# A change to a kernel

A Trainium2 kernel in raw Bass. Each change is traced through the code before it is run; then its result is given, and at the end why.

## The inputs

From the reference program:

~~~python
D_MODEL = 1024
BATCH = 1
SEQ = 256
DEPTH = 1
CONV_CH = D_MODEL // 2
CONV_WIDTH = 31
DA_HEADS = 4
DA_HEAD_DIM = 64
DA_V_DIM = 2 * DA_HEAD_DIM
ATTN_W = DA_HEADS * DA_V_DIM
N_BRANCH = 2
COL_CONV = 2 * CONV_CH
COL_Q = DA_HEADS * 2 * DA_HEAD_DIM
COL_K = DA_HEADS * 2 * DA_HEAD_DIM
COL_V = ATTN_W
COL_GATE = N_BRANCH * D_MODEL
IN_COLS = COL_CONV + COL_Q + COL_K + COL_V + COL_GATE
N_GROUPS = 4
EXPERTS_PER_GROUP = 8
N_EXPERTS = N_GROUPS * EXPERTS_PER_GROUP
TOP_K_IN_GROUP = 2
D_EXPERT = D_MODEL // 2
Q_BLOCK = 128
ROW_BLOCK = 128
EPS = 1e-6
HEAD_DIM = 64
GROUP_WIDTH = D_MODEL // 4
MIX_WIDTH = 4 * GROUP_WIDTH
N_GROUP_HEADS = GROUP_WIDTH // HEAD_DIM
SHORT_CONV_K = 3
DSWA_CONFIGS = ((128, 1), (512, 4), (2048, 16))
POOL_WINDOWS = (2, 4, 8, 16)
POOL_GROUP = GROUP_WIDTH // len(POOL_WINDOWS)
ROPE_THETA = 500000.0
ROPE_DIM = HEAD_DIM // 4
MEM_LEN = 256
XA_HEADS = 4
XA_HEAD_DIM = D_MODEL // XA_HEADS
D_FF = ((8 * D_MODEL // 3 + 127) // 128) * 128
def setup_inputs(seed=0):
    out = dict(first_inputs(seed))
    for name, value in second_inputs(seed + 1).items():
        if name != "x":
            out[name + "_2"] = value
    return out
def setup_inputs(seed=0):
    import zlib
    import numpy as np
    out = dict(_drawn_inputs(seed))
    spreads = {}
    factors = {'conv_ln_b': 2.8,
     'lambda_q1': 3.451,
     'b_router_group': 3.178,
     'b_router_expert': 3.179,
     'g_mix_2': 3.519,
     'b_forget_2': 64.0,
     'pool_scale_2': 8.0,
     'g_xa_2': 8.0,
     'g_mem_2': 8.0,
     'g_ffn_2': 18.015}
    for name, (base, spread) in spreads.items():
        noise = np.random.default_rng([zlib.crc32(name.encode()), seed]).standard_normal(out[name].shape)
        drawn = base * np.exp(spread * noise) if base else spread * noise
        out[name] = __import__('jax').numpy.asarray(drawn.astype(out[name].dtype))
    for name, factor in factors.items():
        out[name] = (out[name] * factor).astype(out[name].dtype)
    return out
~~~

## The kernel

This version passes the check below. Parts that the changes do not touch are left out, as marked.

~~~python
from contextlib import ExitStack
import numpy as np
import concourse.bass as bass
from concourse import mybir
F32 = mybir.dt.float32
I32 = mybir.dt.int32
ALU = mybir.AluOpType
ACT = mybir.ActivationFunctionType
AX = mybir.AxisListType.X
P = 128
T = 256
D = 1024
DC = D // P
TT = T // P
CW = 31
NE, NG, EG = 32, 4, 8
CAP = 32
QUAD = P // CAP
QUADS = NE // QUAD
ROUNDS = T // CAP
FF = 2816
FC = FF // P
RING = 6
UW = DC * 512
EUNITS = 12
EPS = 1e-6
BIG = 1e30
PRE_UNITS = 13
POOLS = (2, 4, 8, 16)
LAM0 = 0.2
MAGIC = 12582912.0
TWO_PI = (6.28125, 0.0019340515136718750, 2 * np.pi - 6.28125 - 0.0019340515136718750)
def constants():
    cols, at, n = [], {}, 0
    def add(name, a):
        nonlocal n
        a = np.asarray(a, np.float32).reshape(P, -1)
        at[name] = (n, n + a.shape[1])
        cols.append(a)
        n += a.shape[1]
# ... lines 41 to 54 left out
    mult = sum(((d >= 0) & (d % dil == 0) & (d <= w)).astype(np.float32) for w, dil in ((128, 1), (512, 4), (2048, 16)))
# ... lines 56 to 65 left out
    add("iota", np.tile(np.arange(CAP), (P, 1)))
    add("round_start", np.tile(np.arange(ROUNDS) * CAP, (P, 1)))
    add("falling", np.tile(8.0 - np.arange(8), (P, 1)))
# ... lines 69 to 72 left out
PARAMS = [("g1", 8), ("taps", 4 * CW), ("conv_b", 4), ("ln_g", 4), ("ln_b", 4), ("q_g", 1), ("k_g", 1), ("sub_g", 1),
          ("g2", 8), ("w_r", DC * 36), ("b_r", 36), ("lam_q", 1), ("lam_k", 1), ("g_mix", 8), ("b_f", 1), ("w_sc", 6),
          ("w_pool", 256), ("pool_g", 2), ("g_xa", 8), ("g_mem", 8), ("g_ffn", 8), ("ff_taps", 2 * FC * 3), ("g_fin", 8)]
def param_places():
    at, n = {}, 0
    for name, w in PARAMS:
        at[name] = (n, n + w)
        n += w
    return at, n
# ... lines 82 to 108 left out
def two_blocks_kernel(nc, A, out, CAT):
    PAT, PW = param_places()
    PLACE = psum_plan()
    CWID = max(b for _, b in CAT.values())
    with ExitStack() as ctx:
        def sb(name, words, dt=F32):
            return ctx.enter_context(nc.sbuf_tensor(name, [P, words], dt))
        def sem(name):
            return ctx.enter_context(nc.semaphore(name))
# ... lines 118 to 126 left out
        mrg = sb("mrg", DC * T)
        pad = sb("pad", 4 * (T + CW - 1))
        att = sb("att", 16 * T)
        rs = sb("rs", 512)
        ms = sb("ms", 512)
        st = sb("st", 128)
        w_f = sb("w_f", DC * 4)
        count_i = sb("count_i", 1, I32)
        bank = [ctx.enter_context(nc.psum_tensor(f"bank{i}", [P, 512], F32)) for i in range(8)]
        def C(name, parts=slice(0, P)):
            a, b = CAT[name]
            return const[parts, a:b]
        def W(name, parts=slice(0, P)):
            a, b = PAT[name]
            return par[parts, a:b]
        def col(name, i, parts=slice(0, P)):
            a, _ = PAT[name]
            return par[parts, a + i:a + i + 1]
        def ch(t, i, n=1, w=T):
            v = t[:, i * w:(i + n) * w]
            return v if n == 1 else v.rearrange("p (c t) -> p c t", c=n)
        def flat(t, a, n):
            return t[:, a:a + n]
# ... lines 150 to 152 left out
        used = [sem(f"weights_used{i}") for i in range(RING)]
        landed_post = [sem(f"weights_landed_post{i}") for i in range(RING)]
        used_post = [sem(f"weights_used_post{i}") for i in range(RING)]
        names = """root const_in par_in x_in pos_in wf_in mem_in out_done dve_step act_step zeroed squares normed lam_in
                   lam_exp qk_ready s_max s_exp a_ready conved conv_dev conv_z conv_sig conv_out attn_out merged
                   logits pair_gap g_exp e_exp member rounds picked pick_step hid_step swt_full rows_full swt rows gate_sig
                   hidden hid_full hidT y_out comb_full added experts_done pos_f ang trig rope rows_zero f_abs f_exp
                   c_rows z_pool y_mix pads_zero up_conv up_sig up_act""".split()
        S = {n: sem(n) for n in names}
        count = {}
        def signal(ins, name, by=1):
            ins.then_inc(S[name], by)
            count[name] = count.get(name, 0) + by
            return count[name]
        def done(eng, ins, name):
            eng.wait_ge(S[name], signal(ins, name))
        def begin(pe, use):
            b, n = PLACE[use]
            if n > 1:
                pe.wait_ge(empty[b], n - 1)
            return bank[b]
        def filled(ins, use):
            ins.then_inc(full[PLACE[use][0]], 1)
        def arrive(eng, use):
            b, n = PLACE[use]
            eng.wait_ge(full[b], n)
            return bank[b]
        def emptied(ins, use):
            ins.then_inc(empty[PLACE[use][0]], 1)
        def copied(eng, use):
            b, n = PLACE[use]
            eng.wait_ge(empty[b], n)
# ... lines 185 to 198 left out
        def halves(w, i):
            return [w[:, :, 512 * i:512 * i + 512]]
# ... lines 201 to 203 left out
        FIRST_UP = len(post)
        post += [[w_up[:, :, a, 256 * i:256 * i + 256] for a in range(2)] for i in range(11)]
        FIRST_DN = len(post)
# ... lines 207 to 213 left out
        def pre_unit(pe, i):
            pe.wait_ge(landed[i % RING], 16 * (i // RING + 1))
            return ring[i % RING]
        def post_unit(pe, j):
            s = (PRE_UNITS + j) % RING
            pe.wait_ge(landed_post[s], parts_landed[j])
            return ring[s]
        def u512(slot):
            return slot[:, :].rearrange("p (k n) -> p k n", k=8)
        def u1024(slot):
            return slot[:, :].rearrange("p (k n) -> p k n", k=4)
        o = 0
        def carve(n):
            nonlocal o
            o += n
            return big[:, o - n:o]
# ... lines 230 to 239 left out
        h2tok = ch(att, 0, TT, D)
        NORMS = {n: 8 * i for i, n in enumerate(("n1", "n2", "nmix", "nxa", "nmem", "nffn", "nfin"))}
        SQUARES = {n: 2 * i for i, n in enumerate(("n1", "qn", "kn", "on", "var", "n2", "nmix", "nxa", "nmem", "nffn", "nfin"))}
        ROOTS = [(("n1", 0), T)] + [((k, i), 512) for k in ("qn", "kn", "on") for i in range(2)]
        ROOTS += [((k, 0), T) for k in ("var", "n2", "nmix", "nxa", "nmem", "nffn", "nfin")]
        ro = 0
        def small(*shape):
            nonlocal ro
            n = int(np.prod(shape))
            v = qko[:, ro:ro + n]
            ro += n
            if len(shape) == 1:
                return v
            names = "abc"[:len(shape)]
            return v.rearrange(f"p ({' '.join(names)}) -> p {' '.join(names)}", **dict(zip(names, shape)))
# ... lines 255 to 270 left out
        c_row, neg_c = (c_rows[:, T * i:T * i + T] for i in range(2))
        f_zero = qko[0:4, 2144 + 2 * T:2144 + 3 * T]
        qc_head = [ch(big, i) for i in (10, 11, 16, 17)]
        st_pos = ms[:, 0:T]
        pos_i = att[0:1, 3072:3072 + T].bitcast(I32)
        up_x = pad[:, 0:4 * (T + 2)].rearrange("p (c t) -> p c t", c=4)
        up_y, up_s = att[:, 0:1024], att[:, 1024:1536]
        block = ctx.enter_context(nc.Block())
        @block.sync
        def _(sp):
            sp.dma_start(const[:, :], A["const"]).then_inc(S["const_in"], 16)
            sp.dma_start(par[:, :], A["par"]).then_inc(S["par_in"], 16)
            for i, src in enumerate(pre):
                if i >= RING:
                    sp.wait_ge(used[i % RING], i // RING)
                dst = ring[i % RING][:, :].rearrange("p (k n) -> p k n", k=src.shape[1])
                sp.dma_start(dst, src).then_inc(landed[i % RING], 16)
            w_g = A["w_gate_e"][0].rearrange("(q j) (u p c) n -> q u p j (c n)", j=QUAD, c=2, p=P)
            w_u = A["w_up_e"][0].rearrange("(q j) (u p c) n -> q u p j (c n)", j=QUAD, c=2, p=P)
            w_d = A["w_down_e"][0].rearrange("(q j) (u p) n -> q u p j n", j=QUAD, p=P)
            def step(q, n):
                for u in range(EUNITS):
                    i = PRE_UNITS + u
                    s = i % RING
                    sp.wait_ge(used[s], n * (EUNITS // RING) + i // RING)
                    w = (w_g, w_u, w_d)[u // 4]
                    sp.dma_start(ring[s][:, :].rearrange("p (j n) -> p j n", j=QUAD),
                                 w[bass.ds(q, 1), u % 4].rearrange("q p j n -> p (q j) n")).then_inc(landed[s], 16)
            with sp.Fori(0, QUADS) as q:
                step(q, q)
            sp.wait_ge(S["rounds"], 1)
            steps = sp.value_load(count_i[0:1, 0:1], min_val=QUADS, max_val=QUADS * ROUNDS)
            with sp.If(steps > QUADS):
                with sp.Fori(QUADS, steps) as n:
                    step(n % QUADS, n)
            with sp.Else():
                pass
            for j, parts in enumerate(post):
                i = PRE_UNITS + j
                s = i % RING
                if j < RING:
                    sp.wait_ge(used[s], steps * (EUNITS // RING) + i // RING)
                else:
                    sp.wait_ge(used_post[s], j // RING)
                if len(parts) == 2:
                    both = ring[s][:, :].rearrange("p (k a n) -> p k a n", k=8, a=2)
                    for a in range(2):
                        sp.dma_start(both[:, :, a], parts[a]).then_inc(landed_post[s], 16)
                else:
                    kn, n = parts[0].shape[1], parts[0].shape[2]
                    dst = ring[s][:, 0:kn * n].rearrange("p (k n) -> p k n", k=kn)
                    sp.dma_start(dst, parts[0]).then_inc(landed_post[s], 16)
            for i in range(4):
                copied(sp, ("out", i))
            sp.dma_start(out[0].rearrange("(t p) d -> p t d", p=P), ch(att, 0, TT, D)).then_inc(S["out_done"], 16)
            sp.wait_ge(S["out_done"], 16)
        @block.gpsimd
        def _(pool):
            pool.memset(pad[:, :], 0.0).then_inc(S["zeroed"], 1)
            pool.wait_ge(S["const_in"], 16)
            for use, width in ROOTS:
                copied(pool, use)
                pool.tensor_tensor(rs[:, 0:width], ms[:, 0:width], C("neg_half").broadcast_to([P, width]),
                                   ALU.pow).then_inc(S["root"], 1)
        @block.tensor
        def _(pe):
            ident, ones = C("ident"), C("ones")
            freed = []
            def tell(mm):
                if freed:
                    mm.then_inc(freed.pop(0), 1)
            def norm_sum(use, src, n=8):
                b = begin(pe, use)
                for c in range(n):
                    if c % (n // 2) == 0:
                        pe.wait_ge(S["squares"], SQUARES[use[0]] + c // (n // 2) + 1)
                    mm = pe.matmul(b[:, 0:T], ones, src[:, c * T:c * T + T], start=(c == 0), stop=(c == n - 1))
                    if c < n - 1:
                        tell(mm)
                filled(mm, use)
            def linear(use, w, m, src, kn=8, at=0, norm=None, last=True):
                b = begin(pe, use) if at == 0 else bank[PLACE[use][0]]
                for k in range(kn):
                    if norm is not None:
                        pe.wait_ge(S["normed"], NORMS[norm] + k + 1)
                    mm = pe.matmul(b[:, at:at + T], w[:, k, P * m:P * m + P], src[:, k * T:k * T + T],
                                   start=(k == 0), stop=(k == kn - 1))
                    if k < kn - 1:
                        tell(mm)
                if last:
                    filled(mm, use)
            def values(use, w, t, n0, n, src):
                b = begin(pe, use)
                for k in range(8):
                    mm = pe.matmul(b[:, 0:n], src[:, k * T + P * t:k * T + P * t + P], w[:, k, n0:n0 + n],
                                   start=(k == 0), stop=(k == 7))
                    if k < 7:
                        tell(mm)
                filled(mm, use)
            def turn(use, parts):
                b = begin(pe, use)
                for at, src in parts:
                    mm = pe.transpose(b[:, at:at + P], src, ident)
                filled(mm, use)
            def scores(use, parts):
                b = begin(pe, use)
                for at, n, lhsT, rhs, first, last in parts:
                    mm = pe.matmul(b[:, at:at + n], lhsT, rhs, start=first, stop=last)
                filled(mm, use)
            pe.wait_ge(S["const_in"], 16)
            pe.wait_ge(S["x_in"], 16)
            xtok = ch(att, 0, TT, D)
            for i in range(4):
# ... lines 384 to 442 left out
            w = u1024(pre_unit(pe, 10))
            pe.wait_ge(S["attn_out"], 2)
            for m in range(8):
                linear(("ao", m), w, m, qko[:, 8 * T:12 * T], 4)
# ... lines 447 to 453 left out
            norm_sum(("n2", 0), sq)
            pe.wait_ge(S["normed"], NORMS["n2"] + 8)
            wr = W("w_r").rearrange("p (k n) -> p k n", k=DC)
            for t in range(TT):
# ... lines 458 to 473 left out
                copied(pe, use)
            pe.wait_ge(S["rounds"], 1)
            steps = pe.value_load(count_i[0:1, 0:1], min_val=QUADS, max_val=QUADS * ROUNDS)
            with pe.Fori(0, steps) as n:
                pe.wait_ge(S["picked"], n * 2 + 2)
                pe.wait_ge(S["added"], n * 4)
                for t in range(TT):
                    mm = pe.transpose(bank[4][:, t * P:t * P + P], wpick[:, t].rearrange("p j s -> p (j s)"), ident)
                mm.then_inc(S["swt_full"], 1)
                for k in range(DC):
# ... lines 484 to 487 left out
                    if k % 4 == 3:
                        mm.then_inc(S["rows_full"], 1)
                def unit(u):
                    i = PRE_UNITS + u
                    pe.wait_ge(landed[i % RING], n * (16 * EUNITS // RING) + 16 * (i // RING + 1))
                    return ring[i % RING], used[i % RING]
                pe.wait_ge(S["rows"], n * 2 + 2)
                pe.wait_ge(S["hidden"], n)
                for part in range(2):
                    for u in range(4):
                        slot, free = unit(4 * part + u)
# ... lines 499 to 502 left out
                                               xeT[:, 2 * u + c, CAP * j:CAP * j + CAP], w[:, j, c],
                                               start=(u == 0 and c == 0), stop=(u == 3 and c == 1))
                        mm.then_inc(free, 1)
                pe.wait_ge(S["hidden"], n + 1)
                for k in range(4):
                    mm = pe.transpose(bank[7][:, P * k:P * k + P], hid[:, P * k:P * k + P], ident)
                mm.then_inc(S["hid_full"], 1)
                pe.wait_ge(S["hidT"], n + 1)
                pe.wait_ge(S["y_out"], n * 2)
                for u in range(4):
                    slot, free = unit(8 + u)
                    w = slot[:, :].rearrange("p (j n) -> p j n", j=QUAD)
# ... lines 515 to 518 left out
                                           start=(u == 0), stop=(u == 3))
                    mm.then_inc(free, 1)
                pe.wait_ge(S["swt"], n + 1)
                pe.wait_ge(S["y_out"], n * 2 + 2)
                for m in range(DC):
                    mm = pe.matmul(bank[4 + m // 2][:, T * (m % 2):T * (m % 2) + T], y_e[:, P * m:P * m + P], swT,
                                   start=True, stop=True)
# ... lines 526 to 532 left out
            def post_free(j):
                freed.append(used_post[(PRE_UNITS + j) % RING])
# ... lines 535 to 558 left out
            b = begin(pe, ("f", 0))
            pe.wait_ge(S["wf_in"], 16)
            for k in range(8):
                mm = pe.matmul(b[0:4, 0:T], w_f[:, 4 * k:4 * k + 4], hT[:, k * T:k * T + T], start=(k == 0), stop=(k == 7))
# ... lines 563 to 589 left out
            def small_attention(name, base, first_item):
                for h in range(4):
                    pe.wait_ge(S["a_ready"], first_item + h + 1)
                    turn(("aT" + name, h), [(kt * T + t * P, att[:, base + 512 * h + T * t + kt * P:][:, 0:P])
                                            for t in range(TT) for kt in range(2)])
            def heads_out(name, v0, uses_v):
                for t in range(TT):
                    copied(pe, (uses_v, t))
                for h2 in range(2):
                    b = begin(pe, ("o" + name, h2))
                    for c in range(2):
                        h = 2 * h2 + c
                        copied(pe, ("aT" + name, h))
                        for kt in range(2):
                            mm = pe.matmul(b[64 * c:64 * c + 64, 0:T], vtok[:, 512 * kt + v0 + 64 * h:][:, 0:64],
                                           sq[:, 512 * h + T * kt:][:, 0:T], start=(kt == 0), stop=(kt == 1))
                    filled(mm, ("o" + name, h2))
# ... lines 607 to 686 left out
            norm_sum(("nfin", 0), sq)
            pe.wait_ge(S["normed"], NORMS["nfin"] + 8)
            for t in range(TT):
                for half in range(2):
                    turn(("out", 2 * t + half), [(c * P, hT[:, (4 * half + c) * T + t * P:][:, 0:P]) for c in range(4)])
        @block.scalar
        def _(act):
            act.dma_start(ch(att, 0, TT, D), A["x"][0].rearrange("(t p) d -> p t d", p=P)).then_inc(S["x_in"], 16)
            act.dma_start(w_f[:, :].rearrange("p (k n) -> p k n", k=DC), w_in2[:, :, 2304:2308]).then_inc(S["wf_in"], 16)
            def move(use, dst, src_n, func=ACT.Copy, scale=1.0, rows=slice(0, P)):
                b = arrive(act, use)
                emptied(act.activation(dst, b[rows, 0:src_n], func, scale=scale), use)
            def square(src, dst, words):
                for i in range(2):
                    h = words // 2
                    signal(act.activation(dst[:, i * h:i * h + h], src[:, i * h:i * h + h], ACT.Square), "squares")
            def exps(use, i, base, scale):
                act.wait_ge(S["s_max"], i + 1)
                s8 = 8 * (i % 8)
                for c in range(2):
                    e = att[:, base + c * T:base + c * T + T]
                    signal(act.activation(e, e, ACT.Exp, bias=st[:, s8 + 2 + c:s8 + 3 + c], scale=scale,
                                          accum_out=st[:, s8 + 4 + c:s8 + 5 + c]), "s_exp")
            for i in range(4):
                move(("xT", i), xT[:, 512 * i:512 * i + 512], 512)
            for i in range(4):
                copied(act, ("xT", i))
            square(xT, sq, DC * T)
            move(("lam", 0), st[:, 102:104], 2, ACT.Exp)
            for m in range(4):
                move(("cg", m), mrg[:, m * T:m * T + T], T, ACT.Sigmoid)
            for at, use in enumerate("qk"):
# ... lines 719 to 722 left out
                square(qko[:, 1024 * at:1024 * at + 1024], sq[:, 1024 * at:1024 * at + 1024], 1024)
            for t in range(TT):
                move(("v", t), vtok[:, 512 * t:512 * t + 512], 512)
            for i in range(8):
                exps("s1", i, 512 * i, 0.125)
            for m in range(16):
                move(("gt", m), big[:, m * T:m * T + T], T, ACT.Sigmoid)
# ... lines 730 to 733 left out
            for h in range(4):
                copied(act, ("o1", h))
            square(qko[:, 2048:3072], sq[:, 0:1024], 1024)
            act.wait_ge(S["conv_dev"], 1)
            square(big[:, 16 * T:20 * T], sq[:, 1024:2048], 1024)
            act.wait_ge(S["conv_z"], 4)
            signal(act.activation(sq[:, 1024:2048], big[:, 16 * T:20 * T], ACT.Sigmoid), "conv_sig")
            for m in range(8):
                copied(act, ("wo", m))
            square(xT, sq, DC * T)
            act.wait_ge(S["logits"], 1)
            signal(act.activation(g_gap, g_gap, ACT.Exp), "g_exp")
            for t in range(TT):
                for half in range(2):
                    move(("h2t", 2 * t + half), att[:, t * D + half * 512:t * D + half * 512 + 512], 512)
            act.dma_start(pos_i, A["positions_2"]).then_inc(S["pos_in"], 16)
            act.wait_ge(S["pair_gap"], 1)
            signal(act.activation(e_gap, e_gap, ACT.Exp), "e_exp")
            act.wait_ge(S["rounds"], 1)
            steps = act.value_load(count_i[0:1, 0:1], min_val=QUADS, max_val=QUADS * ROUNDS)
            with act.Fori(0, steps) as n:
                act.wait_ge(S["swt_full"], n + 1)
                act.activation(swT, bank[4][:, 0:T], ACT.Copy).then_inc(S["swt"], 1)
                for i in range(2):
                    act.wait_ge(S["rows_full"], n * 2 + i + 1)
                    act.activation(xeT[:, 4 * i:4 * i + 4].rearrange("p k s -> p (k s)"), bank[5 + i][:, :],
                                   ACT.Copy).then_inc(S["rows"], 1)
                i = PRE_UNITS + 3
# ... lines 762 to 767 left out
                for i in range(2):
                    act.activation(y_e[:, 512 * i:512 * i + 512], bank[2 + i][:, :], ACT.Copy).then_inc(S["y_out"], 1)
            act.wait_ge(S["experts_done"], 1)
            square(xT, sq, DC * T)
            act.wait_ge(S["ang"], 2)
            signal(act.activation(pad[:, 0:512], pad[:, 0:512], ACT.Sin), "trig")
            for m in range(6):
                move(("pa", m), big[:, m * T:m * T + T], T)
# ... lines 776 to 796 left out
                exps("sb", 8 + i, 512 * i, 0.125)
# ... lines 798 to 804 left out
            act.dma_start(att[:, 2048:4096].rearrange("p (t d) -> p t d", t=TT),
                          A["mem_2"][0].rearrange("(t p) d -> p t d", p=P)).then_inc(S["mem_in"], 16)
            for i in range(4):
                move(("mT", i), sq[:, 512 * i:512 * i + 512], 512)
            for m in range(8):
                copied(act, ("w2", m))
            square(xT, mrg, DC * T)
            for i in range(4):
                copied(act, ("mT", i))
            square(sq, big, DC * T)
            for m in range(8):
                move(("kx", m), big[:, (8 + m) * T:(9 + m) * T], T)
            for u in range(2):
                for t in range(TT):
# ... lines 819 to 827 left out
            for m in range(8):
                copied(act, ("xo", m))
            square(xT, sq, DC * T)
            act.wait_ge(S["pads_zero"], 1)
            for i in range(11):
                if i:
                    act.wait_ge(S["up_conv"], i)
# ... lines 835 to 840 left out
            for m in range(8):
                copied(act, ("dn", m))
            square(xT, sq, DC * T)
            for i in range(4):
                move(("out", i), att[:, 512 * i:512 * i + 512], 512)
        @block.vector
        def _(dve):
            def step(ins):
                done(dve, ins, "dve_step")
            def mean(use, width, n, at=0):
                b = arrive(dve, use)
                emptied(dve.tensor_scalar(ms[:, 0:width], b[:, at:at + width], 1.0 / n, EPS, ALU.mult, ALU.add), use)
                copied(dve, use)
                count["root"] = count.get("root", 0) + 1
                dve.wait_ge(S["root"], count["root"])
            def normalise(use, g, src, dst):
                mean(use, T, D)
                for c in range(DC):
                    signal(dve.scalar_tensor_tensor(out=dst[:, c * T:c * T + T], in0=src[:, c * T:c * T + T],
                                                    scalar=col(g, c), in1=rs[:, 0:T], op0=ALU.mult, op1=ALU.mult), "normed")
            def maxima(use, i, base, scale, mask=None):
                b = arrive(dve, use)
                s = att[:, base:base + 512]
                if mask is None:
                    ins = dve.tensor_copy(s, b[:, :])
                else:
                    ins = dve.tensor_tensor(s, b[:, :], C(mask), ALU.add)
                emptied(ins, use)
                copied(dve, use)
                s8 = 8 * (i % 8)
                step(dve.tensor_reduce(st[:, s8:s8 + 2], s.rearrange("p (t k) -> p t k", t=TT), AX, ALU.max))
                signal(dve.tensor_scalar(st[:, s8 + 2:s8 + 4], st[:, s8:s8 + 2], -scale, None, ALU.mult), "s_max")
            def shares(i, base, mult=None):
                dve.wait_ge(S["s_exp"], 2 * i + 2)
                s8 = 8 * (i % 8)
                s = att[:, base:base + 512].rearrange("p (t k) -> p t k", t=TT)
                if mult is not None:
                    step(dve.tensor_tensor(s, s, C(mult).rearrange("p (t k) -> p t k", t=TT), ALU.mult))
                    step(dve.tensor_reduce(st[:, s8 + 4:s8 + 6], s, AX, ALU.add))
                step(dve.reciprocal(st[:, s8 + 6:s8 + 8], st[:, s8 + 4:s8 + 6]))
                signal(dve.tensor_tensor(s, s, st[:, s8 + 6:s8 + 8].unsqueeze(2).broadcast_to([P, TT, T]), ALU.mult), "a_ready")
            dve.wait_ge(S["const_in"], 16)
            dve.wait_ge(S["par_in"], 16)
            step(dve.memset(st[:, :], 0.0))
            step(dve.tensor_tensor(st[:, 98:99], W("lam_q"), W("lam_k"), ALU.mult))
# ... lines 886 to 892 left out
            normalise(("n1", 0), "g1", xT, hT)
            dve.wait_ge(S["zeroed"], 1)
            rows = pad[:, :].rearrange("p (c t) -> p c t", c=4)
            for m in range(4):
                b = arrive(dve, ("ca", m))
                copied(dve, ("cg", m))
                emptied(dve.tensor_tensor(rows[:, m, CW - 1:], b[:, 0:T], mrg[:, m * T:m * T + T], ALU.mult), ("ca", m))
            for at, use in enumerate(("qn", "kn")):
                for i in range(2):
                    mean((use, i), 512, 64)
                    x = qko[:, 1024 * at + 512 * i:1024 * at + 512 * i + 512]
                    signal(dve.scalar_tensor_tensor(out=x, in0=x, scalar=col(("q_g", "k_g")[at], 0), in1=rs[:, :],
                                                    op0=ALU.mult, op1=ALU.mult), "qk_ready")
            for i in range(8):
                maxima(("s1", i), i, 512 * i, 0.125, "causal")
# ... lines 908 to 927 left out
                    else:
                        signal(ins, "conved")
            for i in range(2):
                mean(("on", i), 512, P)
                x = qko[:, 2048 + 512 * i:2560 + 512 * i]
                for h in range(2):
                    copied(dve, ("o1", 2 * i + h))
                signal(dve.scalar_tensor_tensor(out=x, in0=x, scalar=st[:, 105:106], in1=rs[:, :],
                                                op0=ALU.mult, op1=ALU.mult), "attn_out")
            y4 = big[:, 16 * T:20 * T].rearrange("p (c t) -> p c t", c=4)
            b = arrive(dve, ("mu", 0))
            emptied(dve.tensor_scalar(hT[:, 0:T], b[:, 0:T], 1.0 / 512, None, ALU.mult), ("mu", 0))
            copied(dve, ("mu", 0))
            dve.wait_ge(S["conved"], 4)
            signal(dve.tensor_tensor(y4, y4, hT[:, 0:T].unsqueeze(1).broadcast_to([P, 4, T]), ALU.subtract), "conv_dev")
            mean(("var", 0), T, 512)
            dve.wait_ge(S["conv_dev"], 1)
            step(dve.tensor_tensor(y4, y4, rs[:, 0:T].unsqueeze(1).broadcast_to([P, 4, T]), ALU.mult))
            for m in range(4):
                signal(dve.tensor_scalar(y4[:, m], y4[:, m], col("ln_g", m), col("ln_b", m), ALU.mult, ALU.add), "conv_z")
            dve.wait_ge(S["conv_z"], 4)
            dve.wait_ge(S["conv_sig"], 1)
            signal(dve.tensor_tensor(big[:, 16 * T:20 * T], big[:, 16 * T:20 * T], sq[:, 1024:2048], ALU.mult), "conv_out")
# ... lines 951 to 963 left out
            def residual(use, n=8):
                for m in range(n):
                    b = arrive(dve, (use, m))
                    x = xT[:, m * T:m * T + T]
                    emptied(dve.tensor_tensor(x, b[:, 0:T], x, ALU.add), (use, m))
                for m in range(n):
                    copied(dve, (use, m))
# ... lines 971 to 979 left out
            def first_max(values, n, best, one_hot, tmp):
                fall = C("falling")[:, 0:n].unsqueeze(1).broadcast_to([P, TT, n])
                step(dve.tensor_reduce(best, values, AX, ALU.max))
                step(dve.tensor_tensor(tmp, values, best.unsqueeze(2).broadcast_to([P, TT, n]), ALU.is_equal))
                step(dve.tensor_tensor(tmp, tmp, fall, ALU.mult))
                step(dve.tensor_reduce(tie, tmp, AX, ALU.max))
                step(dve.tensor_tensor(one_hot, tmp, tie.unsqueeze(2).broadcast_to([P, TT, n]), ALU.is_equal))
# ... lines 987 to 1029 left out
            dve.wait_ge(S["rounds"], 1)
            steps = dve.value_load(count_i[0:1, 0:1], min_val=QUADS, max_val=QUADS * ROUNDS)
            iota = C("iota").unsqueeze(1).broadcast_to([P, QUAD, CAP])
            with dve.Fori(0, steps) as n:
                dve.wait_ge(S["rows_full"], n * 2)
                dve.wait_ge(S["added"], n * 4)
                for t in range(TT):
                    here = slot_of[:, t, bass.ds(n * QUAD, QUAD)].unsqueeze(2).broadcast_to([P, QUAD, CAP])
                    dve.tensor_tensor(pick[:, t], here, iota, ALU.is_equal).then_inc(S["pick_step"], 1)
# ... lines 1039 to 1046 left out
                dve.wait_ge(used[i % RING], n * 2 + i // RING + 1)
                dve.tensor_tensor(hid, bank[1][:, :], sig, ALU.mult).then_inc(S["hidden"], 1)
                for i in range(4):
                    dve.wait_ge(S["comb_full"], n * 4 + i + 1)
                    x = xT[:, 512 * i:512 * i + 512]
                    dve.tensor_tensor(x, bank[4 + i][:, :], x, ALU.add).then_inc(S["added"], 1)
            done(dve, dve.memset(st[:, :], 0.0), "experts_done")
            dve.wait_ge(S["pos_in"], 16)
            signal(dve.tensor_copy(st_pos[0:1, :], pos_i), "pos_f")
            b = arrive(dve, ("posb", 0))
# ... lines 1057 to 1092 left out
            for use, at in (("rq", 6), ("rk", 8)):
                b = arrive(dve, (use, 0))
                x = ch(big, at, 2)
                cos = pad[:, 0:T].unsqueeze(1).broadcast_to([P, 2, T])
                sin = pad[:, T:2 * T].unsqueeze(1).broadcast_to([P, 2, T])
                r3 = rs[:, :].rearrange("p (c t) -> p c t", c=2)
                emptied(dve.tensor_tensor(r3, b[:, :].rearrange("p (c t) -> p c t", c=2), sin, ALU.mult), (use, 0))
                copied(dve, (use, 0))
                step(dve.tensor_tensor(x, x, cos, ALU.mult))
# ... lines 1102 to 1169 left out
WEIGHTS = ["x", "w_in", "w_conv_out", "w_attn_out", "w_out", "w_gate_e", "w_up_e", "w_down_e", "mem_2", "positions_2",
           "w_in_2", "w_out_2", "w_xq_2", "w_xkv_2", "w_xo_2", "w_up_2", "w_down_2"]
def lay_out(inputs):
    at, n = param_places()
    par = np.zeros((P, n), np.float32)
    def put(name, a, rows=P):
        i, j = at[name]
        par[0:rows, i:j] = a
    def cols(a):
        return np.asarray(a).reshape(-1, P).T
# ... lines 1180 to 1183 left out
    def taps(a):
        a = np.asarray(a)[0]
        return a.reshape(a.shape[0], -1, P).transpose(2, 1, 0).reshape(P, -1)
# ... lines 1187 to 1197 left out
    i, _ = at["w_pool"]
# ... lines 1199 to 1202 left out
def kernel(**inputs):
# ... lines 1204 to 1210 left out
    A = {name: nc.dram_tensor(f"in_{name}_dram", a.shape, mybir.dt.from_np(a.dtype), kind="ExternalInput").ap()
         for name, a in arrays.items()}
    out = nc.dram_tensor("out_0_dram", (1, T, D), F32, kind="ExternalOutput").ap()
# ... lines 1214 to 1217 left out
~~~

## The check

Each version is built for the chip and then run in the instruction-level simulator with its race detector on. The run must end, and the outputs must be finite and agree with the reference within bounds. A version can fail by a data race, a semaphore race, a deadlock, NaN or inf, wrong values, a read of memory that it has not written, or a refusal by the build. The simulator fills memory that was never written with NaN and refuses most reads of bytes that still belong to an earlier tile.

## Change 1, to the kernel above

~~~diff
--- before.py
+++ after.py
@@ -127,8 +127,7 @@
         mrg = sb("mrg", DC * T)
         pad = sb("pad", 4 * (T + CW - 1))
         att = sb("att", 16 * T)
-        rs = sb("rs", 512)
-        ms = sb("ms", 512)
+        rs2 = [sb(f"rs{i}", 512) for i in range(2)]
         st = sb("st", 128)
         w_f = sb("w_f", DC * 4)
         count_i = sb("count_i", 1, I32)
@@ -153,7 +152,7 @@
         used = [sem(f"weights_used{i}") for i in range(RING)]
         landed_post = [sem(f"weights_landed_post{i}") for i in range(RING)]
         used_post = [sem(f"weights_used_post{i}") for i in range(RING)]
-        names = """root const_in par_in x_in pos_in wf_in mem_in out_done dve_step act_step zeroed squares normed lam_in
+        names = """const_in par_in x_in pos_in wf_in mem_in out_done dve_step act_step zeroed squares normed lam_in
                    lam_exp qk_ready s_max s_exp a_ready conved conv_dev conv_z conv_sig conv_out attn_out merged
                    logits pair_gap g_exp e_exp member rounds picked pick_step hid_step swt_full rows_full swt rows gate_sig
                    hidden hid_full hidT y_out comb_full added experts_done pos_f ang trig rope rows_zero f_abs f_exp
@@ -240,8 +239,9 @@
         h2tok = ch(att, 0, TT, D)
         NORMS = {n: 8 * i for i, n in enumerate(("n1", "n2", "nmix", "nxa", "nmem", "nffn", "nfin"))}
         SQUARES = {n: 2 * i for i, n in enumerate(("n1", "qn", "kn", "on", "var", "n2", "nmix", "nxa", "nmem", "nffn", "nfin"))}
-        ROOTS = [(("n1", 0), T)] + [((k, i), 512) for k in ("qn", "kn", "on") for i in range(2)]
-        ROOTS += [((k, 0), T) for k in ("var", "n2", "nmix", "nxa", "nmem", "nffn", "nfin")]
+        ROOTS = [(("n1", 0), T, D)] + [((k, i), 512, n) for k, n in (("qn", 64), ("kn", 64), ("on", P)) for i in range(2)]
+        ROOTS += [(("var", 0), T, 512)] + [((k, 0), T, D) for k in ("n2", "nmix", "nxa", "nmem", "nffn", "nfin")]
+        TURN = {use: i % 2 for i, (use, _, _) in enumerate(ROOTS)}
         ro = 0
         def small(*shape):
             nonlocal ro
@@ -271,7 +271,7 @@
         c_row, neg_c = (c_rows[:, T * i:T * i + T] for i in range(2))
         f_zero = qko[0:4, 2144 + 2 * T:2144 + 3 * T]
         qc_head = [ch(big, i) for i in (10, 11, 16, 17)]
-        st_pos = ms[:, 0:T]
+        st_pos = rs2[0][:, 0:T]
         pos_i = att[0:1, 3072:3072 + T].bitcast(I32)
         up_x = pad[:, 0:4 * (T + 2)].rearrange("p (c t) -> p c t", c=4)
         up_y, up_s = att[:, 0:1024], att[:, 1024:1536]
@@ -327,11 +327,6 @@
         @block.gpsimd
         def _(pool):
             pool.memset(pad[:, :], 0.0).then_inc(S["zeroed"], 1)
-            pool.wait_ge(S["const_in"], 16)
-            for use, width in ROOTS:
-                copied(pool, use)
-                pool.tensor_tensor(rs[:, 0:width], ms[:, 0:width], C("neg_half").broadcast_to([P, width]),
-                                   ALU.pow).then_inc(S["root"], 1)
         @block.tensor
         def _(pe):
             ident, ones = C("ident"), C("ones")
@@ -474,9 +469,10 @@
                 copied(pe, use)
             pe.wait_ge(S["rounds"], 1)
             steps = pe.value_load(count_i[0:1, 0:1], min_val=QUADS, max_val=QUADS * ROUNDS)
+            pe.sem_inc(S["rows_full"], 1)
             with pe.Fori(0, steps) as n:
                 pe.wait_ge(S["picked"], n * 2 + 2)
-                pe.wait_ge(S["added"], n * 4)
+                pe.wait_ge(S["added"], n * 4 + 1)
                 for t in range(TT):
                     mm = pe.transpose(bank[4][:, t * P:t * P + P], wpick[:, t].rearrange("p j s -> p (j s)"), ident)
                 mm.then_inc(S["swt_full"], 1)
@@ -492,7 +488,7 @@
                     pe.wait_ge(landed[i % RING], n * (16 * EUNITS // RING) + 16 * (i // RING + 1))
                     return ring[i % RING], used[i % RING]
                 pe.wait_ge(S["rows"], n * 2 + 2)
-                pe.wait_ge(S["hidden"], n)
+                pe.wait_ge(S["hidden"], n + 1)
                 for part in range(2):
                     for u in range(4):
                         slot, free = unit(4 * part + u)
@@ -503,12 +499,12 @@
                                                xeT[:, 2 * u + c, CAP * j:CAP * j + CAP], w[:, j, c],
                                                start=(u == 0 and c == 0), stop=(u == 3 and c == 1))
                         mm.then_inc(free, 1)
-                pe.wait_ge(S["hidden"], n + 1)
+                pe.wait_ge(S["hidden"], n + 2)
                 for k in range(4):
                     mm = pe.transpose(bank[7][:, P * k:P * k + P], hid[:, P * k:P * k + P], ident)
                 mm.then_inc(S["hid_full"], 1)
                 pe.wait_ge(S["hidT"], n + 1)
-                pe.wait_ge(S["y_out"], n * 2)
+                pe.wait_ge(S["y_out"], n * 2 + 1)
                 for u in range(4):
                     slot, free = unit(8 + u)
                     w = slot[:, :].rearrange("p (j n) -> p j n", j=QUAD)
@@ -519,7 +515,7 @@
                                            start=(u == 0), stop=(u == 3))
                     mm.then_inc(free, 1)
                 pe.wait_ge(S["swt"], n + 1)
-                pe.wait_ge(S["y_out"], n * 2 + 2)
+                pe.wait_ge(S["y_out"], n * 2 + 3)
                 for m in range(DC):
                     mm = pe.matmul(bank[4 + m // 2][:, T * (m % 2):T * (m % 2) + T], y_e[:, P * m:P * m + P], swT,
                                    start=True, stop=True)
@@ -700,6 +696,10 @@
                 for i in range(2):
                     h = words // 2
                     signal(act.activation(dst[:, i * h:i * h + h], src[:, i * h:i * h + h], ACT.Square), "squares")
+            def root(use):
+                w, n = {u: (w, n) for u, w, n in ROOTS}[use]
+                b = arrive(act, use)
+                emptied(act.activation(rs2[TURN[use]][:, 0:w], b[:, 0:w], ACT.Sqrt, bias=EPS, scale=1.0 / n), use)
             def exps(use, i, base, scale):
                 act.wait_ge(S["s_max"], i + 1)
                 s8 = 8 * (i % 8)
@@ -712,6 +712,7 @@
             for i in range(4):
                 copied(act, ("xT", i))
             square(xT, sq, DC * T)
+            root(("n1", 0))
             move(("lam", 0), st[:, 102:104], 2, ACT.Exp)
             for m in range(4):
                 move(("cg", m), mrg[:, m * T:m * T + T], T, ACT.Sigmoid)
@@ -723,6 +724,9 @@
                 square(qko[:, 1024 * at:1024 * at + 1024], sq[:, 1024 * at:1024 * at + 1024], 1024)
             for t in range(TT):
                 move(("v", t), vtok[:, 512 * t:512 * t + 512], 512)
+            for use in ("qn", "kn"):
+                for i in range(2):
+                    root((use, i))
             for i in range(8):
                 exps("s1", i, 512 * i, 0.125)
             for m in range(16):
@@ -734,13 +738,17 @@
             for h in range(4):
                 copied(act, ("o1", h))
             square(qko[:, 2048:3072], sq[:, 0:1024], 1024)
+            root(("on", 0))
+            root(("on", 1))
             act.wait_ge(S["conv_dev"], 1)
             square(big[:, 16 * T:20 * T], sq[:, 1024:2048], 1024)
+            root(("var", 0))
             act.wait_ge(S["conv_z"], 4)
             signal(act.activation(sq[:, 1024:2048], big[:, 16 * T:20 * T], ACT.Sigmoid), "conv_sig")
             for m in range(8):
                 copied(act, ("wo", m))
             square(xT, sq, DC * T)
+            root(("n2", 0))
             act.wait_ge(S["logits"], 1)
             signal(act.activation(g_gap, g_gap, ACT.Exp), "g_exp")
             for t in range(TT):
@@ -751,11 +759,12 @@
             signal(act.activation(e_gap, e_gap, ACT.Exp), "e_exp")
             act.wait_ge(S["rounds"], 1)
             steps = act.value_load(count_i[0:1, 0:1], min_val=QUADS, max_val=QUADS * ROUNDS)
+            act.sem_inc(S["y_out"], 1)
             with act.Fori(0, steps) as n:
                 act.wait_ge(S["swt_full"], n + 1)
                 act.activation(swT, bank[4][:, 0:T], ACT.Copy).then_inc(S["swt"], 1)
                 for i in range(2):
-                    act.wait_ge(S["rows_full"], n * 2 + i + 1)
+                    act.wait_ge(S["rows_full"], n * 2 + i + 2)
                     act.activation(xeT[:, 4 * i:4 * i + 4].rearrange("p k s -> p (k s)"), bank[5 + i][:, :],
                                    ACT.Copy).then_inc(S["rows"], 1)
                 i = PRE_UNITS + 3
@@ -769,6 +778,7 @@
                     act.activation(y_e[:, 512 * i:512 * i + 512], bank[2 + i][:, :], ACT.Copy).then_inc(S["y_out"], 1)
             act.wait_ge(S["experts_done"], 1)
             square(xT, sq, DC * T)
+            root(("nmix", 0))
             act.wait_ge(S["ang"], 2)
             signal(act.activation(pad[:, 0:512], pad[:, 0:512], ACT.Sin), "trig")
             for m in range(6):
@@ -809,9 +819,11 @@
             for m in range(8):
                 copied(act, ("w2", m))
             square(xT, mrg, DC * T)
+            root(("nxa", 0))
             for i in range(4):
                 copied(act, ("mT", i))
             square(sq, big, DC * T)
+            root(("nmem", 0))
             for m in range(8):
                 move(("kx", m), big[:, (8 + m) * T:(9 + m) * T], T)
             for u in range(2):
@@ -828,6 +840,7 @@
             for m in range(8):
                 copied(act, ("xo", m))
             square(xT, sq, DC * T)
+            root(("nffn", 0))
             act.wait_ge(S["pads_zero"], 1)
             for i in range(11):
                 if i:
@@ -841,23 +854,24 @@
             for m in range(8):
                 copied(act, ("dn", m))
             square(xT, sq, DC * T)
+            root(("nfin", 0))
             for i in range(4):
                 move(("out", i), att[:, 512 * i:512 * i + 512], 512)
         @block.vector
         def _(dve):
             def step(ins):
                 done(dve, ins, "dve_step")
-            def mean(use, width, n, at=0):
-                b = arrive(dve, use)
-                emptied(dve.tensor_scalar(ms[:, 0:width], b[:, at:at + width], 1.0 / n, EPS, ALU.mult, ALU.add), use)
+            def inverse_root(use):
+                w = {u: w for u, w, _ in ROOTS}[use]
                 copied(dve, use)
-                count["root"] = count.get("root", 0) + 1
-                dve.wait_ge(S["root"], count["root"])
+                r = rs2[TURN[use]][:, 0:w]
+                step(dve.reciprocal(r, r))
+                return r
             def normalise(use, g, src, dst):
-                mean(use, T, D)
+                r = inverse_root(use)
                 for c in range(DC):
                     signal(dve.scalar_tensor_tensor(out=dst[:, c * T:c * T + T], in0=src[:, c * T:c * T + T],
-                                                    scalar=col(g, c), in1=rs[:, 0:T], op0=ALU.mult, op1=ALU.mult), "normed")
+                                                    scalar=col(g, c), in1=r, op0=ALU.mult, op1=ALU.mult), "normed")
             def maxima(use, i, base, scale, mask=None):
                 b = arrive(dve, use)
                 s = att[:, base:base + 512]
@@ -899,9 +913,9 @@
                 emptied(dve.tensor_tensor(rows[:, m, CW - 1:], b[:, 0:T], mrg[:, m * T:m * T + T], ALU.mult), ("ca", m))
             for at, use in enumerate(("qn", "kn")):
                 for i in range(2):
-                    mean((use, i), 512, 64)
+                    r = inverse_root((use, i))
                     x = qko[:, 1024 * at + 512 * i:1024 * at + 512 * i + 512]
-                    signal(dve.scalar_tensor_tensor(out=x, in0=x, scalar=col(("q_g", "k_g")[at], 0), in1=rs[:, :],
+                    signal(dve.scalar_tensor_tensor(out=x, in0=x, scalar=col(("q_g", "k_g")[at], 0), in1=r,
                                                     op0=ALU.mult, op1=ALU.mult), "qk_ready")
             for i in range(8):
                 maxima(("s1", i), i, 512 * i, 0.125, "causal")
@@ -928,11 +942,11 @@
                     else:
                         signal(ins, "conved")
             for i in range(2):
-                mean(("on", i), 512, P)
+                r = inverse_root(("on", i))
                 x = qko[:, 2048 + 512 * i:2560 + 512 * i]
                 for h in range(2):
                     copied(dve, ("o1", 2 * i + h))
-                signal(dve.scalar_tensor_tensor(out=x, in0=x, scalar=st[:, 105:106], in1=rs[:, :],
+                signal(dve.scalar_tensor_tensor(out=x, in0=x, scalar=st[:, 105:106], in1=r,
                                                 op0=ALU.mult, op1=ALU.mult), "attn_out")
             y4 = big[:, 16 * T:20 * T].rearrange("p (c t) -> p c t", c=4)
             b = arrive(dve, ("mu", 0))
@@ -940,9 +954,9 @@
             copied(dve, ("mu", 0))
             dve.wait_ge(S["conved"], 4)
             signal(dve.tensor_tensor(y4, y4, hT[:, 0:T].unsqueeze(1).broadcast_to([P, 4, T]), ALU.subtract), "conv_dev")
-            mean(("var", 0), T, 512)
+            r = inverse_root(("var", 0))
             dve.wait_ge(S["conv_dev"], 1)
-            step(dve.tensor_tensor(y4, y4, rs[:, 0:T].unsqueeze(1).broadcast_to([P, 4, T]), ALU.mult))
+            step(dve.tensor_tensor(y4, y4, r.unsqueeze(1).broadcast_to([P, 4, T]), ALU.mult))
             for m in range(4):
                 signal(dve.tensor_scalar(y4[:, m], y4[:, m], col("ln_g", m), col("ln_b", m), ALU.mult, ALU.add), "conv_z")
             dve.wait_ge(S["conv_z"], 4)
@@ -1030,9 +1044,11 @@
             dve.wait_ge(S["rounds"], 1)
             steps = dve.value_load(count_i[0:1, 0:1], min_val=QUADS, max_val=QUADS * ROUNDS)
             iota = C("iota").unsqueeze(1).broadcast_to([P, QUAD, CAP])
+            dve.sem_inc(S["hidden"], 1)
+            dve.sem_inc(S["added"], 1)
             with dve.Fori(0, steps) as n:
-                dve.wait_ge(S["rows_full"], n * 2)
-                dve.wait_ge(S["added"], n * 4)
+                dve.wait_ge(S["rows_full"], n * 2 + 1)
+                dve.wait_ge(S["added"], n * 4 + 1)
                 for t in range(TT):
                     here = slot_of[:, t, bass.ds(n * QUAD, QUAD)].unsqueeze(2).broadcast_to([P, QUAD, CAP])
                     dve.tensor_tensor(pick[:, t], here, iota, ALU.is_equal).then_inc(S["pick_step"], 1)
@@ -1095,7 +1111,7 @@
                 x = ch(big, at, 2)
                 cos = pad[:, 0:T].unsqueeze(1).broadcast_to([P, 2, T])
                 sin = pad[:, T:2 * T].unsqueeze(1).broadcast_to([P, 2, T])
-                r3 = rs[:, :].rearrange("p (c t) -> p c t", c=2)
+                r3 = rs2[1][:, :].rearrange("p (c t) -> p c t", c=2)
                 emptied(dve.tensor_tensor(r3, b[:, :].rearrange("p (c t) -> p c t", c=2), sin, ALU.mult), (use, 0))
                 copied(dve, (use, 0))
                 step(dve.tensor_tensor(x, x, cos, ALU.mult))
~~~

### Trace

1. The hunks, in the diff's order.
- SBUF: `rs` and `ms` (512 words each) become `rs2[0]` and `rs2[1]` (512 words each).
- Names: semaphore `root` goes.
- Tables: `ROOTS` gains the divisor, and `TURN` gives each use a buffer by index parity.
- `st_pos` moves from `ms` to `rs2[0]`.
- GpSimd: the `pow` loop and its `const_in` wait go; the memset of `pad` stays.
- Tensor: `sem_inc` on `rows_full`, and the waits on `added`, `hidden` and `y_out` rise by one.
- Scalar: new `root`, a `Sqrt` from PSUM into `rs2`, called for all 14 uses; `sem_inc` on `y_out`; the `rows_full` wait rises by one.
- Vector: `mean` becomes `inverse_root`, a reciprocal in place; consumers read `r`; `sem_inc` on `hidden` and `added`; the loop waits rise by one.
- Rope: `r3` moves from `rs` to `rs2[1]`.

2. Space. Two 512-word tensors replace two 512-word tensors, so SBUF growth is zero. No PSUM tensor is added.

3. GpSimd removal. `pool.memset(pad[:, :], 0.0).then_inc(S["zeroed"], 1)` remains, and Vector still runs `dve.wait_ge(S["zeroed"], 1)`. The lost `const_in` wait guarded only the `neg_half` read. Nothing printed still names `S["root"]`, `rs` or `ms`. Closed for the printed lines.

4. Arithmetic and operands. The old result was (sum/n + EPS)^-0.5. The new one is `ACT.Sqrt` with `scale=1.0 / n` and `bias=EPS`, then `dve.reciprocal`. The Trainium skill gives ACTIVATE as func(scale·in + bias), with immediate or per-partition bias, and recommends this kind of reciprocal-and-square-root pairing over `Rsqrt`. Scalar may read PSUM and write SBUF. Divisors match: D for n1, 64 for qn and kn, P for on, 512 for var, D for the rest. How the builder carries a float bias of 1e-6 for `Sqrt` is not printed, so it stays a small build risk.

5. Expert-loop offsets, `rows_full`. Tensor adds 1 before the loop and then 2 per trip. Trip 0: Vector waits for 1 (met by the `sem_inc`), and Scalar waits for 2 and 3. Trip 5: Vector waits for 11 = 1 + 10, and Scalar waits for 12 and 13. With 8 steps the last trip waits for 15, then 16 and 17. All agree with the old conditions plus one. Could the first wait be met by a row matmul instead? Tensor waits for `picked` before those matmuls, and `picked` follows Vector's wait, so no.

6. `added`. Vector adds 1, then 4 per trip. Tensor and Vector wait for n·4 + 1: 1 at trip 0, 21 at trip 5, 29 at trip 7. `hidden`: Vector adds 1, then 1 per trip; Tensor waits n + 1 and n + 2, that is 1 and 2, later 8 and 9. `y_out`: Scalar adds 1, then 2 per trip; Tensor waits n·2 + 1 and n·2 + 3. At n = 0 that is 1 and 3, at n = 7 it is 15 and 17. Each initial increment sits after only the `rounds` wait and `value_load`, so no cycle forms there. Closed; the left-out loop lines are not judged.

7. Bank accounting. `root` does `arrive(act, use)` and `emptied(..., use)`, replacing Vector's single fill wait and single empty. `inverse_root` does `copied(dve, use)`, a wait for that empty. Counts per bank remain one fill and one empty per use, and the reciprocal therefore follows the `Sqrt` write. `step` makes each reciprocal complete before the multiply that reads `r`. Read-after-write closes.

8. The other direction: who holds Scalar back until Vector has finished with a buffer? By index, `TURN` gives:
- n1: 0
- qn0: 1
- qn1: 0
- kn0: 1
- kn1: 0
- on0: 1
- on1: 0
- var: 1
- n2: 0
- nmix: 1
- nxa: 0
- nmem: 1
- nffn: 0
- nfin: 1

For n1 then qn1 (buffer 0): q projections read `hT`, and `linear` can wait for `normed`, so the chain through the projection and its square can put the n1 reads first. The projection calls are left out, but that data dependence is needed anyway.

9. qn0 then kn0 (buffer 1). Scalar's lines are:
`for use in ("qn", "kn"):` / `for i in range(2):` / `root((use, i))`.
Scalar writes `rs2[1]` for qn0, `rs2[0]` for qn1, `rs2[1]` for kn0 and `rs2[0]` for kn1, and before each it waits only for `full` of that use's bank. Vector per use does `copied`, the reciprocal in place, then `scalar_tensor_tensor(... in1=r ...)` signalling `qk_ready`. No Scalar wait on `qk_ready` or `dve_step` stands between the four roots.

10. Could Tensor's fill of kn0 carry the order? `norm_sum` waits for `squares`; both squares of q and k are issued by Scalar ahead of all four roots, before `move(("v", t), ...)`. The `begin` wait covers earlier tenants of the bank. The qn banks are now emptied by Scalar itself: `emptied(act.activation(rs2[TURN[use]]...` , so an empty no longer says that Vector read anything. Vector's printed empties before this loop are the `ca` ones, which precede qn0. Between qn0 and kn0 Vector empties no bank and signals only `dve_step` and `qk_ready`. The only possible carrier is a Tensor wait on `qk_ready` or `dve_step` before kn0's sums. Tensor's lines there are left out, but the kn sums need k's squares, not normalised q, and the old single `ms` was protected by Vector's own order, so the old scheme needed no such wait.

11. A schedule: Tensor has filled all four sums while Scalar moves v. Scalar roots qn0, qn1 and then kn0. Vector has finished the last `ca` multiply and is at the reciprocal or multiply of qn0, reading `rs2[1]`. Scalar's kn0 write meets those accesses. kn1 over qn1 in `rs2[0]` is the same. Vector's `copied` waits order its reads after Scalar's first write, not before the second one. This is an unordered write after read on SBUF, and a multiply hit by it would take a square root in place of its inverse.

12. Remaining reuses. on0 and on1 follow the attention, which follows `qk_ready`. var reuses on0's buffer after `act.wait_ge(S["conv_dev"], 1)`, and Vector signals that after the on0 multiply in its FIFO. n2 reuses on1's buffer after the `merged` data path. nmix reuses var's buffer after `act.wait_ge(S["experts_done"], 1)`, and Vector signals that after the var multiply. nxa, nmem, nffn and nfin sit behind residuals. `st_pos` uses buffer 0 after n2, and `r3` uses buffer 1 between nmix and nmem. No second fault is established here.

13. Deadlock. Scalar's roots each need Tensor fills whose squares Scalar has already issued. A root placed ahead of a move such as lam, or a v move ahead of the qn roots, could block only if `psum_plan` shares a bank awkwardly; the plan is left out, so only a small chance remains.

14. Weighing. The offset semaphores and arithmetic close. The two-buffer rotation for qn and kn lacks a Vector-to-Scalar edge: two buffers serve four roots with nothing returning a buffer. The forecast is a data race on `rs2[1]` and `rs2[0]`, with a build refusal of the bias or a bank deadlock as lesser possibilities.

Verdict before the run: it fails with a data race (chance of passing: 17 in 100).

### Result

The version failed with a data race.

~~~text
RaceCondition: Single-core race (core 0)
WRITE(rs1) without proper synchronization with prior op WRITE(rs1) which is DVE instruction #20, but this WRITE is only synchronized with DVE instructions through #19.
Prior Instruction I-3239 : DVE Reciprocal wait:S[bank_empty0]>=4 out=[dt.float32@rs1_set:[[512, 128], [1, 512]]] in=[dt.float32@rs1_set:[[512, 128], [1, 512]]]  update:S[dve_step]++1
Current Instruction I-2728 : ACT Activation wait:S[bank_full2]>=4 out=[dt.float32@rs1_set:[[512, 128], [1, 512]]] in=[dt.float32@bank2_set:[[512, 128], [1, 512]], 0.000001, 0.015625, 0] func=ActivationFunctionType.Sqrt  update:S[bank_empty2]++1
~~~

## Trying a fix

Steps 9 to 11 found this. Scale 0.015625 is 1/64, so the `Sqrt` waiting on `bank_full2` is kn0's into `rs1`; DVE #20 is qn0's reciprocal there, while Scalar is ordered only through #19. Scalar must wait for the `qk_ready` count of the buffer's previous reader.

~~~diff
--- before.py
+++ after.py
@@ -727,4 +727,6 @@
             for use in ("qn", "kn"):
                 for i in range(2):
+                    if use == "kn":
+                        act.wait_ge(S["qk_ready"], i + 1)
                     root((use, i))
             for i in range(8):
~~~

Count 1 follows qn0's multiply and count 2 qn1's, so both kn roots come after the last Vector access to their buffers. Vector raises all counts in order, so later increments are safe. Those multiplies need only the qn roots, issued earlier, and Vector's old order already put kn after them, so a new cycle is unlikely. Remaining risks are later buffer reuses or expert-loop counts that rest on left-out lines. Chance of passing: 79 in 100.

The patched version passed the check.

The run confirms that the wait closes the reported race and that the expert-loop offsets stand; the patched version was not run on a chip. The patch cures the fault with the two edges needed, and gives up running the kn roots ahead of the qn multiplies. "Those multiplies need only the qn roots" is too narrow: Vector's queue also holds them behind the `ca` multiplies, which wait for the `cg` moves. No other printed place needs mending.

## Why change 1 failed

The rule is in the message: a write must be ordered after the last access of the buffer's earlier use. The Trainium skill's overview says that engines run in parallel and synchronise only through semaphores.

The old protection went with `mean`: Vector emptied each sum's bank by a `tensor_scalar` queued behind its earlier multiplies, and the GpSimd power that wrote `rs` waited for that empty.

A chip could be harmed too: a multiply could read a square root instead of its inverse (not run).

The trace in hindsight. The forecast was right. Steps 8 to 11 decided it: step 9 names the missing Scalar wait, and step 11 the schedule. Step 11 is too narrow where it calls the fault a write after read: the message pairs kn0's write with the write of qn0's in-place reciprocal. Step 10 is loose where it says the old `ms` "was protected by Vector's own order": Vector's wait on `root` also held its next write behind the GpSimd read. Step 10 also rested on left-out Tensor lines. Step 4's doubt is settled: 0.000001 was built as the bias. Step 13's bank deadlock did not occur in the patched version, which keeps the roots in place. The offsets of steps 5 and 6 stand there too, and step 12's finding of no second fault agrees with its pass.

To carry over. When a consumer's bank release moves to a producer on another engine, check that each later write into a rotated SBUF buffer is still ordered after the last access of that buffer's earlier use.
